# A change to a kernel

A Trainium2 kernel in Tile. Each change is traced through the code before it is run; then its result is given, and at the end why.

## The inputs

From the reference program:

~~~python
D_MODEL = 1024
BATCH = 1
SEQ = 256
DEPTH = 2
D_FF = 2816
CHUNK = 128
A_GROUPS = 4
A_GROUP_CH = 128
A_HALF = A_GROUPS * A_GROUP_CH
N_HEADS = 8
HEAD_DIM = 64
ATT_W = N_HEADS * HEAD_DIM
IDX_HEADS = 8
IDX_DIM = 64
TOPK_MAX = 256
Q_BLOCK = 128
ROPE_THETA = 10000.0
EPS = 1e-6
SPLIT_SIZES = (A_HALF, A_HALF, ATT_W, ATT_W, ATT_W, IDX_HEADS * IDX_DIM, IDX_DIM, IDX_HEADS, D_MODEL, D_MODEL)
SPLIT_POINTS = tuple(int(v) for v in np.cumsum(SPLIT_SIZES)[:-1])
N_IN = int(sum(SPLIT_SIZES))
N_HEADS_2 = 4
BRANCH_WIDTH = N_HEADS_2 * HEAD_DIM
N_BRANCHES = 4
RMS_EPS = 1e-6
DSW_PATTERNS = ((128, 1), (512, 4), (2048, 16))
MLA_Q_RANK = 192
MLA_KV_RANK = 128
MLA_NOPE_DIM = 64
MLA_ROPE_DIM = 32
MLA_V_DIM = 64
NSA_CMP_BLOCK = 32
NSA_CMP_STRIDE = 16
NSA_CMP_HIDDEN = 128
NSA_SEL_BLOCK = 64
NSA_TOP_N = 16
NSA_WINDOW = 512
NSA_KV_DIM = 64
NSA_FORCE_SCORE = 1e9
N_ALIBI_HEADS = 8
D_IN = sum(w for _, w in IN_SPLITS)
_drawn_inputs = setup_inputs
def setup_inputs(seed=0):
    out = dict(first_inputs(seed))
    for name, value in second_inputs(seed + 1).items():
        if name != "x":
            out[name + "_2"] = value
    return out
def setup_inputs(seed=0):
    import zlib
    import numpy as np
    out = dict(_drawn_inputs(seed))
    spreads = {}
    factors = {'b_gate': 7.769,
     'gmlp_ln_g': 4.687,
     'gmlp_ln_b': 8.0,
     'mla_q_norm_2': 8.0,
     'mla_kv_norm_2': 7.045,
     'nsa_pos_2': 4.08,
     'nsa_b1_2': 8.0,
     'nsa_b2_2': 8.0,
     'b_merge_2': 8.0}
    for name, (base, spread) in spreads.items():
        noise = np.random.default_rng([zlib.crc32(name.encode()), seed]).standard_normal(out[name].shape)
        drawn = base * np.exp(spread * noise) if base else spread * noise
        out[name] = __import__('jax').numpy.asarray(drawn.astype(out[name].dtype))
    for name, factor in factors.items():
        out[name] = (out[name] * factor).astype(out[name].dtype)
    return out
~~~

## The kernel

This version passes the check below. Parts that the changes do not touch are left out, as marked.

~~~python
import math
from contextlib import ExitStack
import numpy as np
import concourse.bass as bass
import concourse.tile as tile
from concourse import mybir
F32 = mybir.dt.float32
F32R = mybir.dt.float32r
BF16 = mybir.dt.bfloat16
AF = mybir.ActivationFunctionType
ALU = mybir.AluOpType
AX = mybir.AxisListType
D = 1024
T = 256
P = 128
DFF = 2816
DEPTH = 2
EPS = 1e-6
NEG = -1e30
PICKED = -2e38
CH = 2048
R = np.arange
def _tiles(k):
    return [(a, min(P, k - a)) for a in range(0, k, P)]
def _block_chunks(out, key, name, idx, rows, cols):
    per = CH // len(cols)
    if per >= len(rows) > 4:
        per = 4
# ... lines 29 to 55 left out
def _plan():
    out = []
    k8 = _tiles(D)
    def ffn(s, l):
        for b in range(11):
            cols = np.concatenate([b * 256 + R(256), DFF + b * 256 + R(256)])
            _block_chunks(out, (s, l, "gu", b), f"ffn{s}_w_gu", (l,), k8, cols)
        for cb in range(2):
# ... lines 64 to 66 left out
        for n, cols in L1_BLOCKS:
            _block_chunks(out, ("m", l, n), "w_in", (l,), k8, cols)
        for cb in range(2):
            _block_chunks(out, ("m", l, "pa", cb), "w_pa", (l,), _tiles(512), cb * 512 + R(512))
            _block_chunks(out, ("m", l, "pb", cb), "w_pb", (l,), _tiles(512), cb * 512 + R(512))
        for cb in range(2):
# ... lines 73 to 75 left out
        for n, cols in L2_BLOCKS:
# ... lines 77 to 84 left out
        for cb in range(2):
            _block_chunks(out, ("s", l, "out", cb), "w_out_2", (l,), k8, cb * 512 + R(512))
    return out
PLAN = _plan()
def _pack_weights(inputs):
    flat = np.empty(sum(P * len(rows) * len(cols) for _, _, _, rows, cols in PLAN), np.float32)
    at = 0
    for _, name, idx, rows, cols in PLAN:
# ... lines 93 to 108 left out
def _tables():
# ... lines 110 to 114 left out
    mult = (dist <= 128) * 1 + (dist % 4 == 0) * 1 + (dist % 16 == 0) * 1
# ... lines 116 to 119 left out
    t = R(T).reshape(2, P).T
    dc = t[:, :, None] - (R(15) * 16 + 31)[None, None, :]
    tcmp = np.stack([np.where(dc >= 0, -float(c) * dc, NEG) for c in sc], axis=2)
    strict = np.zeros((P, 384))
    strict[:, :P] = np.where(i[:, None] < i[None, :], 0.0, NEG)
    strict[:, 256:] = strict[:, :P]
# ... lines 126 to 132 stand in the diff
    n = -(-v.shape[-1] // P)
    if n * P != v.shape[-1]:
        v = np.concatenate([v, np.zeros(n * P - v.shape[-1], v.dtype)])
    return v.reshape(n, P).T
def _pack_cols(inp):
    parts = []
    for l in range(DEPTH):
        for n in ("ffn1_norm", "mix_norm", "ffn2_norm", "norm_g_2", "mla_q_norm_2", "mla_kv_norm_2"):
            parts.append((f"{n}{l}", _cols(inp[n][l])))
        parts.append((f"bs{l}", inp["gmlp_b_s"][l].T))
        parts.append((f"b1{l}", inp["nsa_b1_2"][l].T))
        parts.append((f"b2k{l}", np.concatenate([inp["nsa_b2_2"][l, 0]] * 2)[:, None]))
        pos = inp["nsa_pos_2"][l].reshape(2, 16, P)
        parts.append((f"pos{l}", np.concatenate([pos[0].T, pos[1].T], axis=1)))
        w2 = inp["nsa_w2_2"][l]
# ... lines 148 to 154 stand in the diff
    def __getitem__(self, k):
        return self.tiles[k // 2][:, k % 2]
class K:
    def __init__(self, nc, tc, ctx, t, cols_at, tabs_at, stop):
        self.nc, self.tc, self.t, self.stop = nc, tc, t, stop
        self.cols_at, self.tabs_at = cols_at, tabs_at
        pool = lambda n, b, **k: ctx.enter_context(tc.tile_pool(name=n, bufs=b, **k))
        self.const = pool("const", 1)
        self.w = pool("w", 4)
        self.s = pool("s", 2)
        self.big = pool("big", 1)
# ... lines 166 to 168 left out
        at = 0
        for i, (key, _, _, rows, cols) in enumerate(PLAN):
# ... lines 171 to 173 left out
        self.ready = {}
        self.n = 0
    def acc(self):
        self.n += 1
        return self.psA.tile([P, 512], F32, tag="acc", name=f"acc{self.n}")
    def misc(self):
        self.n += 1
        return self.psB.tile([P, 512], F32, tag="misc", name=f"misc{self.n}")
# ... lines 182 to 190 stand in the diff
    def col(self, name):
        a, n = self.cols_at[name]
        return self.cols[:, a:a + n]
    def tab(self, name):
# ... lines 195 to 201 stand in the diff
        i = self.next_chunk
        if i >= len(PLAN):
            return
        self.next_chunk += 1
        key, _, _, rows, cols = PLAN[i]
        n = len(rows) * len(cols)
# ... lines 208 to 223 stand in the diff
        while self.next_chunk <= min(i + self.AHEAD, len(PLAN) - 1):
            self.emit_chunk()
        return self.ready.pop(key)
    def chunks(self, key):
        c = 0
        while key + (c,) in self.pos:
            yield c, PLAN[self.pos[key + (c,)][0]]
            c += 1
    def gemm(self, key, xh, xl):
        nc = self.nc
        plan = list(self.chunks(key))
        nk = sum(len(p[3]) for _, p in plan)
        N = len(plan[0][1][4])
# ... lines 237 to 249 stand in the diff
        nc = self.nc
        m = len(parts[0])
# ... lines 252 to 258 stand in the diff
        tmp = self.tl([P, 2], "rt", 2)
        if m == 2:
            nc.gpsimd.tensor_tensor(tmp, ss[:, 0], ss[:, 1], op=ALU.add)
        else:
            tmp = ss[:, 0]
        ms = self.tl([P, 2], "rm", 2)
# ... lines 265 to 281 stand in the diff
                g = gain[:, j + kk:j + kk + 1]
                nc.scalar.activation(xh[:, kk], v[:, kk], AF.Copy, scale=g)
                nc.vector.scalar_tensor_tensor(xl[:, kk], v[:, kk], g, xh[:, kk].bitcast(F32),
                                               op0=ALU.mult, op1=ALU.subtract)
        else:
            nc.scalar.activation(xh, v, AF.Copy, scale=scale)
            nc.vector.scalar_tensor_tensor(xl, v, scale, xh.bitcast(F32), op0=ALU.mult, op1=ALU.subtract)
        return xh, xl
    def heads_t(self, src, n=4, rows=P, scales=(1.0, 1.0)):
        nc = self.nc
        out = []
        for j in range(0, n, 2):
            tp = self.misc()
# ... lines 295 to 314 stand in the diff
                    nc.vector.tensor_tensor(y, ps[t], x[t][cb], op=ALU.add)
                new[t][cb] = y
        return new
    def softmax_pv(self, t, nh, score, bias, scale, v, y_of):
        nc = self.nc
        nk = P * (t + 1)
        mx = self.tl([P, nh], f"mx{nh}", 3)
        sums = self.tl([P, nh], f"sm{nh}", 4)
        order = [h for g in range(0, nh, 4) for h in (g, g + 2, g + 1, g + 3)]
        sb = {}
        for j in range(0, nh, 2):
            ps = self.misc().rearrange("p (h k) -> p h k", h=2)
# ... lines 327 to 333 stand in the diff
                                               scale=-scale, scalar=3e38, accum_out=mx[:, h:h + 1])
        for h in order:
            nc.scalar.activation(sb[h], sb[h], AF.Exp, bias=mx[:, h:h + 1], scale=-1.0, accum_out=sums[:, h:h + 1])
        blocks = [(h, kt) for h in order for kt in range(t + 1)]
        for b0 in range(0, len(blocks), 4):
            tp = self.misc()
# ... lines 340 to 346 stand in the diff
        rs = self.tl([P, nh], f"rs{nh}", 4)
        nc.vector.reciprocal(rs, sums)
        return rs
    def rope(self, dst, src, r, table, t, nh, d):
        nc = self.nc
        half = d // 2
        tb = table.rearrange("p (t c) -> p t c", t=2)[:, t]
# ... lines 354 to 361 stand in the diff
        return a, b
    def ffn(self, x, s, l):
        nc = self.nc
        xh, xl = self.norm_t(x, self.col(f"ffn{s}_norm{l}"))
        r = self.rrms(x, D)
        ah, al = Pairs([]), Pairs([])
        for b in range(11):
            ps = self.gemm((s, l, "gu", b), xh, xl)
            a = []
            for t in range(2):
                sg = self.t1("sg")
# ... lines 373 to 376 left out
            h, lo = self.split_pair(lambda k, t: a[t][:, (k % 2) * P:(k % 2 + 1) * P], None, 2 * b)
# ... lines 378 to 380 left out
    def mixer1(self, x, l):
        nc = self.nc
        xh, xl = self.norm_t(x, self.col(f"mix_norm{l}"))
        r = self.rrms(x, D)
        rt = lambda t: r[:, t:t + 1]
        big = self.big
# ... lines 387 to 398 stand in the diff
        for t in range(2):
            a, b = self.rope(None, ps[t].rearrange("p (h d) -> p h d", d=64), rt(t), rope64, t, 5, 64)
            nc.vector.tensor_add(qi[t][:, 0:4], a[:, 0:4], b[:, 0:4])
            nc.vector.tensor_add(ki[t], a[:, 4:5].to_broadcast([P, 2, 64]), b[:, 4:5].to_broadcast([P, 2, 64]))
        ps = self.gemm(("m", l, "qib"), xh, xl)
# ... lines 404 to 415 left out
        bias = []
        for t in range(2):
            nk = P * (t + 1)
            cz = causal[:, (1 - t) * P:]
            sc = None
            for j0, s in ((0, 0), (0, 1), (2, 0), (2, 1)):
                ps2 = self.misc().rearrange("p (s k) -> p s k", s=2)[:, :, :nk]
                sl = slice(s * 64, (s + 1) * 64)
# ... lines 424 to 430 stand in the diff
                    new = self.t1("sc")
                    nc.vector.scalar_tensor_tensor(new[:, :nk], rl[:, j, :nk], wi[:, t, h:h + 1],
                                                   cz if sc is None else sc, op0=ALU.mult, op1=ALU.add)
                    sc = new[:, :nk]
            for _ in range(8):
                m8 = self.tl([P, 8], "m8", 2)
# ... lines 437 to 441 left out
            nc.vector.tensor_scalar(drop[:, :nk], sc, 0.5 * PICKED, NEG, op0=ALU.is_gt, op1=ALU.mult)
            bt = self.t1("bias")
            nc.vector.tensor_add(bt[:, :nk], drop[:, :nk], cz)
            bias.append(bt[:, :nk])
        def roped(name):
            ps = self.gemm(("m", l, name), xh, xl)
# ... lines 448 to 454 stand in the diff
        q = roped("q")
        qt = self.heads_t(lambda j, t: q[t][:, 2 * j:2 * j + 2])
        k = roped("k")
        kt_ = self.heads_t(lambda j, t: k[t][:, 2 * j:2 * j + 2])
        u, va, v = [], [], []
# ... lines 460 to 466 stand in the diff
        for t in range(2):
            st = self.tl([P, 6], "bn", 2)
            nc.vector.bn_stats(st, va[t])
            mv = self.tl([P, 2], "mv", 2)
            nc.vector.bn_aggr(mv, st)
            ve = self.tl([P, 1], "ve", 2)
# ... lines 473 to 488 stand in the diff
                                               op0=ALU.add, op1=ALU.mult)
            ya.append(y)
        yb = []
        for t in range(2):
            yps = self.misc()
            def score(h, o, t=t):
                s = slice(64 * (h % 2), 64 * (h % 2) + 64)
                nc.tensor.matmul(o, qt[h // 2][s, t * P:(t + 1) * P], kt_[h // 2][s, :P * (t + 1)],
                                 start=True, stop=True)
# ... lines 498 to 518 stand in the diff
        for cb in range(2):
# ... lines 520 to 538 stand in the diff
    def mixer2(self, x, l, first):
        nc = self.nc
        big = self.big
        if first:
            g = self.tl([P, 8], "fg", 1)
            nc.vector.tensor_mul(g, self.col("norm_g_2" + str(l)), self.col("final_norm"))
            xh, xl = self.norm_t(x, g)
            r1 = self.rrms(x, D)
            fn = [self.bcast_row(self.t["final_norm"][c * 512:(c + 1) * 512], 512, "fn") for c in range(2)]
# ... lines 548 to 554 stand in the diff
            r2 = self.rrms(x, D)
            r = self.tl([P, 2], "r12", 1)
            nc.gpsimd.tensor_tensor(r, r1, r2, op=ALU.mult)
        else:
            xh, xl = self.norm_t(x, self.col("norm_g_2" + str(l)))
            r = self.rrms(x, D)
# ... lines 561 to 576 stand in the diff
            src = ps[t][:, 364:492].rearrange("p (c d) -> p c d", c=2)
            nc.scalar.activation(z, src[:, :, None, :].to_broadcast([P, 2, 2, 64]), AF.Copy, scale=rt(t))
            kv2.append(z)
        rq = self.rrms([[p0[t][:, :192]] for t in range(2)], 192)
        rkv = self.rrms([[p0[t][:, 192:320]] for t in range(2)], 128)
        tq = self.misc()
        for t in range(2):
            nc.tensor.transpose(tq[:, t * P:(t + 1) * P], p0[t][:, 0:128], self.ident)
        for t in range(2):
            nc.tensor.transpose(tq[:64, T + t * P:T + (t + 1) * P], p0[t][:, 128:192], self.ident)
        tk = self.misc()
# ... lines 588 to 594 stand in the diff
        nc.scalar.activation(ckt, tk[:, :T], AF.Copy, scale=kg[:, 0:1])
        bq, bk, bv = [], [], []
        rope32 = self.tab("rope32")
        for t in range(2):
            sl = slice(t * P, (t + 1) * P)
            pq = self.misc()[:, :384]
            nc.tensor.matmul(pq, cqt[:, 0, sl], uq[0], start=True, stop=False)
# ... lines 602 to 614 stand in the diff
            nc.vector.tensor_add(y[:, :, 64:], a.to_broadcast([P, 4, 32]), b.to_broadcast([P, 4, 32]))
            bk.append(y)
            y = self.t1("bv")
            nc.scalar.activation(y, pk[:, 256:], AF.Copy, scale=rkv[:, t:t + 1])
            bv.append(y)
        bqt = self.heads_t(lambda j, t: bq[t][:, j], rows=96)
        bkt = self.heads_t(lambda j, t: bk[t][:, j], rows=96)
# ... lines 622 to 626 left out
        hid = self.tl([P, 2, 16], "hid", 1)
        hps = self.misc()
        for c in range(2):
            blk = self.t1("blk", (P, 16, 15))
            for par in range(2):
                s = slice(par * 64, par * 64 + 64)
# ... lines 633 to 639 stand in the diff
                                 start=(q == 0), stop=(q == 15))
        for c in range(2):
            nc.vector.tensor_scalar(hid[:, c, :15], hps[:, c * 16:c * 16 + 15], self.col(f"b1{l}")[:, c:c + 1], None,
                                    op0=ALU.add)
        h15 = hid[:, :, :15]
        t1 = self.tl([P, 2, 15], "ge1", 1)
        nc.vector.tensor_mul(t1, h15, h15)
        t2 = self.tl([P, 2, 15], "ge2", 1)
        nc.vector.tensor_scalar(t2, t1, 0.044715, 1.0, op0=ALU.mult, op1=ALU.add)
# ... lines 649 to 651 left out
        nc.scalar.activation(t4, t3, AF.Tanh, scale=math.sqrt(2.0 / math.pi))
# ... lines 653 to 662 left out
        kct = self.tl([P, 15], "kct", 1)
        nc.vector.tensor_scalar(kct, cps[:, 0:15], self.col(f"b2k{l}")[:, 0:1], None, op0=ALU.add)
        for h in range(4):
            s = slice(32 * h, 32 * h + 32)
            nc.vector.tensor_tensor(self.vblk[s, h * 64:(h + 1) * 64], cps[s, 64:128], b2v[s], op=ALU.add)
# ... lines 668 to 674 stand in the diff
            nc.scalar.activation(z[:, 0], ps[t][:, 448:512], AF.Copy, scale=rt(t))
            nc.scalar.activation(z[:, 1], ps[t][:, 384:448], AF.Copy, scale=rt(t))
            ksd.append(z)
        cqk = self.heads_t(lambda j, t: ksd[t] if j == 3 else p1[t][:, (0, 128, 384)[j]:(128, 256, 512)[j]])
        def qk_t(name, qscale):
# ... lines 680 to 686 stand in the diff
        sg = {}
# ... lines 688 to 703 stand in the diff
        def plain(i, score, bias, scale, v):
            out = []
            for t in range(2):
                yps = self.misc()
                rs = self.softmax_pv(t, 4, lambda h, o, t=t: score(h, o, t),
                                     lambda h, t=t: bias(h)[:, (1 - t) * P:], scale, v,
                                     lambda h, yps=yps: yps[:, h * 64:(h + 1) * 64])
# ... lines 711 to 723 left out
        tcmp = self.tab("tcmp").rearrange("p (t h n) -> p t h n", t=2, h=4)
        yc = []
        for t in range(2):
            tsl = slice(t * P, (t + 1) * P)
            gc = self.tl([P, 4, 3], "gc", 2)
            gth = self.tl([P, 12], "gct", 2)
# ... lines 730 to 732 left out
            for s in range(2):
                sps = self.misc()
                sl = slice(64 * s, 64 * s + 64)
# ... lines 736 to 759 left out
            parts = [(oc, rc)]
            for b in range(2):
                yps = self.misc()
# ... lines 763 to 766 left out
                rs = self.softmax_pv(t, 4, score, lambda h, t=t: tcc[:, h, (1 - t) * P:], 0.125,
                                     lambda h, kt, b=b: p1[kt][:, 256 + b * 64:320 + b * 64],
                                     lambda h, yps=yps: yps[:, h * 64:(h + 1) * 64])
# ... lines 770 to 783 left out
            nc.vector.tensor_mul(y, total, sg[2, t])
            yc.append(y)
        finish(2, yc)
        aqk = qk_t("aqk", 1.0)
# ... lines 788 to 833 stand in the diff
        mh, ml = Pairs([]), Pairs([])
        m = [[None, None], [None, None]]
        for what, i in MERGE_ORDER:
            for cb in range(2):
                if what == "m":
# ... lines 839 to 862 stand in the diff
    def run(self):
        nc, t = self.nc, self.t
        x = [[None, None], [None, None]]
# ... lines 866 to 879 stand in the diff
        self.negones = self.const.tile([P, P], F32, name="negones")
        nc.gpsimd.memset(self.negones, -1.0)
# ... lines 882 to 888 stand in the diff
        nc.gpsimd.memset(self.vblk, 0.0)
        self.pcmp = []
        for i in range(2):
            y = self.const.tile([P, 4, 32], F32, name=f"pcmp{i}")
            nc.gpsimd.memset(y, 0.0)
            self.pcmp.append(y)
# ... lines 895 to 900 left out
        lo, hi = self.stop
        if lo:
            first = [i for i, p in enumerate(PLAN) if p[0][:2] == STEP_KEYS[lo]][0]
            self.next_chunk = first
        for s in steps[lo:hi]:
            x = s(x)
        out = t["out"][0]
        if hi == len(steps):
            r = self.rrms(x, D)
# ... lines 910 to 916 stand in the diff
            for c in range(2):
# ... lines 918 to 920 left out
def build(inputs, stop=(0, 8)):
    import concourse.bacc as bacc
    inp = {n: np.asarray(a) for n, a in inputs.items()}
    tabs, cols = _tables(), _pack_cols(inp)
    tabs_at, cols_at = {}, {}
    for parts, at in ((tabs, tabs_at), (cols, cols_at)):
# ... lines 927 to 930 left out
    w1 = inp["nsa_w1_2"].reshape(DEPTH, 2, 16, P, P).transpose(0, 1, 3, 2, 4).reshape(DEPTH, 2, P, 16 * P)
# ... lines 932 to 954 left out
~~~

## The check

Each version is built for the chip and then run in the instruction-level simulator with its race detector on. The run must end, and the outputs must be finite and agree with the reference within bounds. A version can fail by a data race, a semaphore race, a deadlock, NaN or inf, wrong values, a read of memory that it has not written, or a refusal by the build. The simulator fills memory that was never written with NaN and refuses most reads of bytes that still belong to an earlier tile. Tile gives a tile its slot at its first write; tiles of one tag take their slots in the order in which the code first writes them, while other ready work may be reordered; a deadlock over slots is found when the kernel is built.

## Change 1, to the kernel above

~~~diff
--- before.py
+++ after.py
@@ -126,7 +126,7 @@
     tri = np.where(i[:, None] >= i[None, :], -1.0, 0.0)
     parts = [("ident", np.eye(P)), ("causal", causal), ("rope64", _rope_table(64).reshape(P, -1)),
              ("rope32", _rope_table(32).reshape(P, -1)), ("ta", ta.reshape(P, -1)), ("tc", tc.reshape(P, -1)),
-             ("tcmp", tcmp.reshape(P, -1)), ("strict", strict), ("tri", tri)]
+             ("tcmp", tcmp.reshape(P, -1)), ("tri", tri), ("strict", strict)]
     return [(n, np.ascontiguousarray(a.reshape(P, -1), dtype=np.float32)) for n, a in parts]
 def _cols(v):
     v = np.asarray(v)
@@ -148,7 +148,10 @@
         parts.append((f"w2{l}", np.concatenate([w2[0], w2[0], w2[1]], axis=1)))
     parts.append(("final_norm", _cols(inp["final_norm"])))
     return parts
-N2, N1 = 38, 12
+STORE = {"x": 6, "xt": 8, "m": 11, "e": 11, "g": 11, "a": 7, "mg": 4}
+N1 = 14
+SPLIT = 1024
+NRAW, NSPLIT = 3, 3
 class Pairs:
     def __init__(self, tiles):
         self.tiles = tiles
@@ -182,9 +185,9 @@
     def tl(self, shape, tag, bufs=2, dt=F32, pool=None):
         self.n += 1
         return (pool or self.s).tile(shape, dt, tag=tag, name=f"{tag}_{self.n}", bufs=bufs)
-    def t2(self, name, shape=(P, 512), dt=F32):
+    def t2(self, name, role, shape=(P, 512), dt=F32):
         self.n += 1
-        return self.big.tile(list(shape), dt, tag="t2", name=f"{name}_{self.n}", bufs=N2)
+        return self.big.tile(list(shape), dt, tag=role, name=f"{name}_{self.n}", bufs=STORE[role])
     def t1(self, name, shape=(P, 256), dt=F32):
         self.n += 1
         return self.big.tile(list(shape), dt, tag="t1", name=f"{name}_{self.n}", bufs=N1)
@@ -195,7 +198,7 @@
         a, n = self.tabs_at[name]
         return self.tabs[:, a:a + n]
     def bcast_row(self, src, n, name):
-        x = self.t2(name, (P, n))
+        x = self.t2(name, "e", (P, n))
         self.nc.gpsimd.dma_start(x, bass.AP(tensor=src.tensor, offset=src.offset, ap=[[0, P], [1, n]]))
         return x
     def emit_chunk(self):
@@ -208,16 +211,23 @@
         at = self.pos[key][1]
         nc = self.nc
         with self.tc.high_priority():
-            raw = self.w.tile([P, CH], F32, tag="raw", name=f"raw{i}", bufs=4)
+            raw = self.w.tile([P, CH], F32, tag="raw", name=f"raw{i}", bufs=NRAW)
             src = self.t["weights"]
             nc.sync.dma_start(raw[:, :n], bass.AP(tensor=src.tensor, offset=src.offset + at, ap=[[n, P], [1, n]]))
-            hi = self.w.tile([P, CH], F32R, tag="hi", name=f"hi{i}", bufs=4)
-            lo = self.w.tile([P, CH], F32R, tag="lo", name=f"lo{i}", bufs=4)
-            nc.scalar.activation(hi[:, :n], raw[:, :n], AF.Copy)
-            nc.vector.tensor_sub(lo[:, :n], raw[:, :n], hi[:, :n].bitcast(F32))
-        shape = dict(k=len(rows))
-        self.ready[key] = (hi[:, :n].rearrange("p (k c) -> p k c", **shape),
-                           lo[:, :n].rearrange("p (k c) -> p k c", **shape))
+            per = max(1, SPLIT // len(cols))
+            parts = []
+            for k0 in range(0, len(rows), per):
+                k1 = min(k0 + per, len(rows))
+                m = (k1 - k0) * len(cols)
+                x = raw[:, k0 * len(cols):k1 * len(cols)]
+                hi = self.w.tile([P, SPLIT], F32R, tag="hi", name=f"hi{i}_{k0}", bufs=NSPLIT)
+                lo = self.w.tile([P, SPLIT], F32R, tag="lo", name=f"lo{i}_{k0}", bufs=NSPLIT)
+                nc.scalar.activation(hi[:, :m], x, AF.Copy)
+                nc.vector.tensor_sub(lo[:, :m], x, hi[:, :m].bitcast(F32))
+                for k in range(k1 - k0):
+                    sl = slice(k * len(cols), (k + 1) * len(cols))
+                    parts.append((hi[:, sl], lo[:, sl]))
+        self.ready[key] = parts
     AHEAD = 3
     def take(self, key):
         i = self.pos[key][0]
@@ -237,13 +247,12 @@
         ps = [self.acc()[:, :N] for _ in range(2)]
         k = 0
         for c, (_, _, _, rows, _) in plan:
-            hi, lo = self.take(key + (c,))
-            for j in range(len(rows)):
+            for hi, lo in self.take(key + (c,)):
                 for t in range(2):
                     sl = slice(t * P, (t + 1) * P)
-                    nc.tensor.matmul(ps[t], xh[k][:, sl], hi[:, j], start=(k == 0), stop=False)
-                    nc.tensor.matmul(ps[t], xh[k][:, sl], lo[:, j], start=False, stop=False)
-                    nc.tensor.matmul(ps[t], xl[k][:, sl], hi[:, j], start=False, stop=(k == nk - 1))
+                    nc.tensor.matmul(ps[t], xh[k][:, sl], hi, start=(k == 0), stop=False)
+                    nc.tensor.matmul(ps[t], xh[k][:, sl], lo, start=False, stop=False)
+                    nc.tensor.matmul(ps[t], xl[k][:, sl], hi, start=False, stop=(k == nk - 1))
                 k += 1
         return ps
     def rrms(self, parts, width, mult=None):
@@ -252,7 +261,7 @@
         ss = self.tl([P, m, 2], "ss", 2)
         for c in range(m):
             for t in range(2):
-                junk = self.t2("junk")
+                junk = self.t2("junk", "a")
                 x = parts[t][c]
                 nc.scalar.activation(junk[:, :x.shape[-1]], x, AF.Square, accum_out=ss[:, c, t:t + 1])
         r = self.tl([P, 2], "r", 3)
@@ -265,17 +274,17 @@
         nc.gpsimd.tensor_scalar(ms, tmp, 1.0 / width, EPS, op0=ALU.mult, op1=ALU.add)
         nc.gpsimd.tensor_tensor(r, ms, self.neghalf, op=ALU.pow)
         return r
-    def split_t(self, src, gain, nk, scale=1.0):
-        hl = [self.split_pair(src, gain, j, scale) for j in range(0, nk, 2)]
+    def split_t(self, src, gain, nk, scale=1.0, role="m"):
+        hl = [self.split_pair(src, gain, j, scale, role) for j in range(0, nk, 2)]
         return Pairs([h for h, _ in hl]), Pairs([l for _, l in hl])
-    def split_pair(self, src, gain, j, scale=1.0):
+    def split_pair(self, src, gain, j, scale=1.0, role="m"):
         nc = self.nc
         tp = self.misc()
         for kk in range(2):
             for t in range(2):
                 nc.tensor.transpose(tp[:, kk * T + t * P:kk * T + (t + 1) * P], src(j + kk, t), self.ident)
-        xh = self.t2("xh", (P, 2, T), F32R)
-        xl = self.t2("xl", (P, 2, T), F32R)
+        xh = self.t2("xh", {"n": "m"}.get(role, role), (P, 2, T), F32R)
+        xl = self.t2("xl", {"m": "e", "n": "m"}.get(role, role), (P, 2, T), F32R)
         v = tp.rearrange("p (k t) -> p k t", k=2)
         if gain is not None:
             for kk in range(2):
@@ -295,20 +304,20 @@
             for kk in range(2):
                 for t in range(2):
                     nc.tensor.transpose(tp[:rows, kk * T + t * P:kk * T + (t + 1) * P], src(j + kk, t), self.ident)
-            y = self.t2("ht", (P, 2, T))
+            y = self.t2("ht", "g", (P, 2, T))
             nc.scalar.activation(y[:rows], tp[:rows].rearrange("p (k t) -> p k t", k=2), AF.Copy,
                                  scale=scales[j // 2])
             out.append(y)
         return Pairs(out)
     def norm_t(self, x, gain):
-        return self.split_t(lambda k, t: x[t][k // 4][:, (k % 4) * P:(k % 4 + 1) * P], gain, 8)
+        return self.split_t(lambda k, t: x[t][k // 4][:, (k % 4) * P:(k % 4 + 1) * P], gain, 8, role="xt")
     def residual(self, x, key, xh, xl, half):
         nc = self.nc
         new = [[None, None], [None, None]]
         for cb in range(2):
             ps = self.gemm(key + (cb,), xh, xl)
             for t in range(2):
-                y = self.t2("x")
+                y = self.t2("x", "x")
                 if half:
                     nc.vector.scalar_tensor_tensor(y, ps[t], 0.5, x[t][cb], op0=ALU.mult, op1=ALU.add)
                 else:
@@ -327,7 +336,7 @@
             two = list(enumerate(order[j:j + 2]))
             for n, h in two:
                 score(h, ps[:, n, :nk])
-            y = self.t2("sb", (P, 2, T))
+            y = self.t2("sb", "a", (P, 2, T))
             for n, h in two:
                 sb[h] = y[:, n, :nk]
                 nc.vector.tensor_tensor_reduce(sb[h], ps[:, n, :nk], bias(h), op0=ALU.add, op1=ALU.min,
@@ -340,7 +349,7 @@
             four = blocks[b0:b0 + 4]
             for n, (h, kt) in enumerate(four):
                 nc.tensor.transpose(tp[:, n * P:(n + 1) * P], sb[h][:, kt * P:(kt + 1) * P], self.ident)
-            pt = self.t2("pt")
+            pt = self.t2("pt", "a")
             nc.scalar.activation(pt, tp, AF.Copy)
             for n, (h, kt) in enumerate(four):
                 nc.tensor.matmul(y_of(h), pt[:, n * P:(n + 1) * P], v(h, kt), start=(kt == 0), stop=(kt == t))
@@ -354,8 +363,8 @@
         c = tb[:, None, :d].to_broadcast([P, nh, d])
         s1 = tb[:, None, d:d + half].to_broadcast([P, nh, half])
         s2 = tb[:, None, d + half:].to_broadcast([P, nh, half])
-        a = self.t2("ra", (P, nh, d))
-        b = self.t2("rb", (P, nh, d))
+        a = self.t2("ra", "e", (P, nh, d)) if d == 64 else self.tl([P, nh, d], "ra", 2)
+        b = self.t2("rb", "e", (P, nh, d)) if d == 64 else self.tl([P, nh, d], "rb", 2)
         nc.vector.scalar_tensor_tensor(a, src, r, c, op0=ALU.mult, op1=ALU.mult)
         nc.vector.scalar_tensor_tensor(b[:, :, :half], src[:, :, half:], r, s1, op0=ALU.mult, op1=ALU.mult)
         nc.vector.scalar_tensor_tensor(b[:, :, half:], src[:, :, :half], r, s2, op0=ALU.mult, op1=ALU.mult)
@@ -387,12 +396,12 @@
         rope64 = self.tab("rope64")
         lng = self.bcast_row(self.t["gmlp_ln_g"][l], 512, "lng")
         lnb = self.bcast_row(self.t["gmlp_ln_b"][l], 512, "lnb")
-        wst = self.t2("wst", (P, 4, P))
+        wst = self.t2("wst", "a", (P, 4, P))
         nc.gpsimd.dma_start(wst, self.t["wst"][l])
-        wsm = self.t2("wsm", (P, 4, P))
+        wsm = self.t2("wsm", "a", (P, 4, P))
         nc.gpsimd.affine_select(wsm, wst, pattern=[[0, 4], [1, P]], compare_op=ALU.is_ge, fill=0.0,
                                 base=0, channel_multiplier=-1)
-        qi = [self.t2("qi", (P, 8, 64)) for _ in range(2)]
+        qi = [self.t2("qi", "g", (P, 8, 64)) for _ in range(2)]
         ki = [self.t1("ki", (P, 2, 64)) for _ in range(2)]
         wi = self.tl([P, 2, 8], "wi", 1)
         ps = self.gemm(("m", l, "qia"), xh, xl)
@@ -424,7 +433,7 @@
                 for j in range(2):
                     nc.tensor.matmul(ps2[:, j], qit[j0 + j][sl, t * P:(t + 1) * P], kit[sl, :nk],
                                      start=True, stop=True)
-                rl = self.t2("rl", (P, 2, T))
+                rl = self.t2("rl", "a", (P, 2, T))
                 nc.scalar.activation(rl[:, :, :nk], ps2, AF.Relu)
                 for j in range(2):
                     h = 2 * (j0 + j) + s
@@ -448,7 +457,7 @@
             out = []
             for t in range(2):
                 a, b = self.rope(None, ps[t].rearrange("p (h d) -> p h d", d=64), rt(t), rope64, t, 8, 64)
-                y = self.t2("qr", (P, 8, 64))
+                y = self.t2("qr", "g", (P, 8, 64))
                 nc.vector.tensor_add(y, a, b)
                 out.append(y)
             return out
@@ -460,7 +469,7 @@
         for name, out, f in (("u", u, AF.Gelu_apprx_tanh), ("va", va, AF.Gelu_apprx_tanh), ("v", v, AF.Copy)):
             ps = self.gemm(("m", l, name), xh, xl)
             for t in range(2):
-                y = self.t2(name)
+                y = self.t2(name, "g" if name == "v" else "e")
                 nc.scalar.activation(y, ps[t], f, scale=rt(t))
                 out.append(y)
         ya = []
@@ -473,16 +482,16 @@
             nc.gpsimd.tensor_scalar(ve, mv[:, 1:2], EPS, None, op0=ALU.add)
             rs = self.tl([P, 1], "lr", 2)
             nc.gpsimd.tensor_tensor(rs, ve, self.neghalf[:, :1], op=ALU.pow)
-            vn = self.t2("vn")
+            vn = self.t2("vn", "e")
             nc.vector.tensor_scalar(vn, va[t], mv[:, 0:1], rs, op0=ALU.subtract, op1=ALU.mult)
-            vg = self.t2("vg")
+            vg = self.t2("vg", "e")
             nc.vector.tensor_mul(vg, vn, lng)
-            vb = self.t2("vb")
+            vb = self.t2("vb", "e")
             nc.vector.tensor_add(vb, vg, lnb)
             mx = self.misc()
             for g in range(4):
                 nc.tensor.matmul(mx[:, g * P:(g + 1) * P], wsm[:, g], vb[:, g * P:(g + 1) * P], start=True, stop=True)
-            y = self.t2("ya")
+            y = self.t2("ya", "e")
             for g in range(4):
                 sl = slice(g * P, (g + 1) * P)
                 nc.vector.scalar_tensor_tensor(y[:, sl], mx[:, sl], self.col(f"bs{l}")[:, g:g + 1], u[t][:, sl],
@@ -498,21 +507,21 @@
             rs = self.softmax_pv(t, 8, score, lambda h, t=t: bias[t], 0.125,
                                  lambda h, kt: v[kt][:, h * 64:(h + 1) * 64],
                                  lambda h, yps=yps: yps[:, h * 64:(h + 1) * 64])
-            y = self.t2("yb")
+            y = self.t2("yb", "g")
             nc.vector.tensor_tensor(y.rearrange("p (h d) -> p h d", h=8), yps.rearrange("p (h d) -> p h d", h=8),
                                     rs[:, :, None].to_broadcast([P, 8, 64]), op=ALU.mult)
             yb.append(y)
         cut = lambda y: (lambda j, t: y[t][:, j * P:(j + 1) * P])
-        yah, yal = self.split_t(cut(ya), None, 4)
-        ybh, ybl = self.split_t(cut(yb), None, 4)
+        yah, yal = self.split_t(cut(ya), None, 4, role="n")
+        ybh, ybl = self.split_t(cut(yb), None, 4, role="n")
         th = {}
         for i in (0, 2, 1, 3):
             bg = self.bcast_row(self.t["b_gate"][l, i * 512:(i + 1) * 512], 512, "bg")
             ps = self.gemm(("m", l, f"g{i}"), xh, xl)
             for t in range(2):
-                z = self.t2("gz")
+                z = self.t2("gz", "e")
                 nc.vector.scalar_tensor_tensor(z, ps[t], rt(t), bg, op0=ALU.mult, op1=ALU.add)
-                g = self.t2("g")
+                g = self.t2("g", "e")
                 nc.scalar.activation(g, z, AF.Tanh, scale=0.5)
                 th[i, t] = g
         mh, ml = Pairs([]), Pairs([])
@@ -520,19 +529,19 @@
             pa = self.gemm(("m", l, "pa", cb), yah, yal)
             m = []
             for t in range(2):
-                y = self.t2("mp")
+                y = self.t2("mp", "a")
                 nc.vector.scalar_tensor_tensor(y, th[cb, t], 1.0, pa[t], op0=ALU.add, op1=ALU.mult)
                 m.append(y)
             pb = self.gemm(("m", l, "pb", cb), ybh, ybl)
             mm = []
             for t in range(2):
-                y = self.t2("mq")
+                y = self.t2("mq", "a")
                 nc.vector.scalar_tensor_tensor(y, th[2 + cb, t], 1.0, pb[t], op0=ALU.add, op1=ALU.mult)
-                z = self.t2("mg")
+                z = self.t2("mg", "mg")
                 nc.vector.tensor_add(z, m[t], y)
                 mm.append(z)
             for j in range(0, 4, 2):
-                h, lo = self.split_pair(lambda k, t: mm[t][:, k * P:(k + 1) * P], None, j, 0.5)
+                h, lo = self.split_pair(lambda k, t: mm[t][:, k * P:(k + 1) * P], None, j, 0.5, "n")
                 mh.tiles.append(h)
                 ml.tiles.append(lo)
         return self.residual(x, ("m", l, "out"), mh, ml, False)
@@ -548,7 +557,7 @@
             new = [[None, None], [None, None]]
             for c in range(2):
                 for t in range(2):
-                    y = self.t2("x")
+                    y = self.t2("x", "x")
                     nc.vector.scalar_tensor_tensor(y, x[t][c], r1[:, t:t + 1], fn[c], op0=ALU.mult, op1=ALU.mult)
                     new[t][c] = y
             x = new
@@ -561,16 +570,18 @@
         rt = lambda t: r[:, t:t + 1]
         rh = self.tl([P, 2], "rh", 1)
         nc.vector.tensor_scalar(rh, r, 0.5, None, op0=ALU.mult)
-        uq = [self.t2("uq", (P, 384)) for _ in range(2)]
+        uq = [self.t2("uq", "e", (P, 384)) for _ in range(2)]
         nc.gpsimd.dma_start(uq[0], self.t["uq"][l, 0:P])
         nc.gpsimd.dma_start(uq[1][:64], self.t["uq"][l, P:192])
-        ukv = self.t2("ukv")
+        ukv = self.t2("ukv", "e")
         nc.gpsimd.dma_start(ukv, self.t["ukv"][l])
-        b2v = self.bcast_row(self.t["nsa_b2_2"][l, 1], 64, "b2v")
+        b2v = self.tl([P, 64], "b2v", 1)
+        src = self.t["nsa_b2_2"][l, 1]
+        nc.gpsimd.dma_start(b2v, bass.AP(tensor=src.tensor, offset=src.offset, ap=[[0, P], [1, 64]]))
         ps = self.gemm(("s", l, "p0"), xh, xl)
         p0, kv2 = [], []
         for t in range(2):
-            y = self.t2("p0", (P, 364))
+            y = self.t2("p0", "g", (P, 364))
             nc.scalar.activation(y, ps[t][:, :364], AF.Copy, scale=rt(t))
             p0.append(y)
             z = self.t1("kv2", (P, 2, 2, 64))
@@ -588,7 +599,7 @@
         for t in range(2):
             nc.tensor.transpose(tk[:, t * P:(t + 1) * P], p0[t][:, 192:320], self.ident)
         qg, kg = self.col(f"mla_q_norm_2{l}"), self.col(f"mla_kv_norm_2{l}")
-        cqt = self.t2("cqt", (P, 2, T))
+        cqt = self.t2("cqt", "g", (P, 2, T))
         nc.scalar.activation(cqt[:, 0], tq[:, :T], AF.Copy, scale=qg[:, 0:1])
         nc.scalar.activation(cqt[:64, 1], tq[:64, T:], AF.Copy, scale=qg[:64, 1:2])
         ckt = self.t1("ckt")
@@ -602,13 +613,13 @@
             nc.tensor.matmul(pq, cqt[:64, 1, sl], uq[1][:64], start=False, stop=True)
             pk = self.misc()
             nc.tensor.matmul(pk, ckt[:, sl], ukv, start=True, stop=True)
-            y = self.t2("bq", (P, 4, 96))
+            y = self.t2("bq", "g", (P, 4, 96))
             pq4 = pq.rearrange("p (h d) -> p h d", h=4)
             nc.scalar.activation(y[:, :, :64], pq4[:, :, :64], AF.Copy, scale=rq[:, t:t + 1])
             a, b = self.rope(None, pq4[:, :, 64:], rq[:, t:t + 1], rope32, t, 4, 32)
             nc.vector.tensor_add(y[:, :, 64:], a, b)
             bq.append(y)
-            y = self.t2("bk", (P, 4, 96))
+            y = self.t2("bk", "g", (P, 4, 96))
             nc.scalar.activation(y[:, :, :64], pk[:, :256].rearrange("p (h d) -> p h d", h=4), AF.Copy,
                                  scale=rkv[:, t:t + 1])
             a, b = self.rope(None, p0[t][:, 320:352].rearrange("p (h d) -> p h d", h=1), 1.0, rope32, t, 1, 32)
@@ -633,7 +644,7 @@
                 base = tpc[s, c * T + par:c * T + par + 1]
                 src = bass.AP(tensor=base.tensor, offset=base.offset, ap=[list(base.ap[0]), [2, 16], [16, 15]])
                 nc.vector.tensor_tensor(blk[s], src, pos[s, c, :, None].to_broadcast([64, 16, 15]), op=ALU.add)
-            w1 = self.w.tile([P, CH], F32, tag="raw", name=f"w1_{l}{c}", bufs=4)
+            w1 = self.w.tile([P, CH], F32, tag="raw", name=f"w1_{l}{c}", bufs=NRAW)
             nc.sync.dma_start(w1, self.t["w1"][l, c])
             for q in range(16):
                 nc.tensor.matmul(hps[:, c * 16:c * 16 + 15], w1[:, q * P:(q + 1) * P], blk[:, q],
@@ -668,7 +679,7 @@
         ps = self.gemm(("s", l, "p1"), xh, xl)
         p1, ksd = [], []
         for t in range(2):
-            y = self.t2("p1")
+            y = self.t2("p1", "g")
             nc.scalar.activation(y, ps[t], AF.Copy, scale=rt(t))
             p1.append(y)
             z = self.t1("ksd", (P, 2, 64))
@@ -680,7 +691,7 @@
             ps = self.gemm(("s", l, name), xh, xl)
             rows = []
             for t in range(2):
-                y = self.t2("qk")
+                y = self.t2("qk", "g")
                 nc.scalar.activation(y, ps[t], AF.Copy, scale=rt(t))
                 rows.append(y)
             return self.heads_t(lambda j, t: rows[t][:, j * P:(j + 1) * P], scales=(qscale, 1.0))
@@ -688,16 +699,16 @@
         for n, name in enumerate(("gab", "gcd")):
             ps = self.gemm(("s", l, name), xh, xl)
             for t in range(2):
-                th = self.t2("gth")
+                th = self.t2("gth", "e")
                 nc.scalar.activation(th, ps[t], AF.Tanh, scale=rh[:, t:t + 1])
-                g = self.t2("ggx")
+                g = self.t2("ggx", "e")
                 nc.scalar.activation(g, ps[t], AF.Copy, scale=rt(t))
-                y = self.t2("sg")
+                y = self.t2("sg", "g")
                 nc.vector.scalar_tensor_tensor(y, th, 1.0, g, op0=ALU.add, op1=ALU.mult)
                 sg[2 * n, t], sg[2 * n + 1, t] = y[:, :256], y[:, 256:]
         yt = {}
         def finish(i, y):
-            yt[i] = self.split_t(lambda k, t: y[t][:, k * P:(k + 1) * P], None, 2, 0.5)
+            yt[i] = self.split_t(lambda k, t: y[t][:, k * P:(k + 1) * P], None, 2, 0.5, "n")
         h4 = lambda a: a.rearrange("p (h d) -> p h d", h=4)
         causal = self.tab("causal")
         ta, tcc = h4(self.tab("ta")), h4(self.tab("tc"))
@@ -788,46 +799,47 @@
         ps = self.gemm(("s", l, "adv"), xh, xl)
         adv = []
         for t in range(2):
-            y = self.t2("adv")
+            y = self.t2("adv", "g")
             nc.scalar.activation(y, ps[t], AF.Copy, scale=rt(t))
             adv.append(y)
         plain(0, score_a, lambda h: ta[:, h], 0.125, lambda h, kt: adv[kt][:, h * 64:(h + 1) * 64])
         dqk = qk_t("dqk", 0.125)
-        yps = [self.misc() for _ in range(2)]
-        e = [self.t2("de", (P, 384)) for _ in range(4)]
-        ln = [self.t2("dl", (P, 384)) for _ in range(4)]
-        zs = []
-        for h in range(4):
-            s = slice(64 * (h % 2), 64 * (h % 2) + 64)
-            z = self.acc()[:, :384]
-            kh, qh = dqk[2 + h // 2][s], dqk[h // 2][s]
-            nc.tensor.matmul(z, self.identb, self.strictb, start=True, stop=True, skip_group_check=True)
-            nc.tensor.matmul(z[:, :T], kh[:, :P], qh, start=False, stop=True, skip_group_check=True)
-            nc.tensor.matmul(z[:, T:], kh[:, P:], qh[:, P:], start=False, stop=True, skip_group_check=True)
-            ab = self.t2("dab", (P, 384))
-            nc.scalar.activation(ab, z, AF.Abs)
-            nc.scalar.activation(e[h], ab, AF.Exp, scale=-1.0)
-            zs.append(z)
-        for h in range(4):
-            nc.scalar.activation(ln[h], e[h], AF.Ln, bias=1.0)
-        for h in range(4):
-            z = zs[h]
-            sp = self.t2("dsp", (P, 384))
-            nc.vector.scalar_tensor_tensor(sp, z, 0.0, ln[h], op0=ALU.max, op1=ALU.add)
-            nc.tensor.matmul(z[:, :T], self.tab("tri"), sp[:, :T], start=False, stop=True, skip_group_check=True)
-            nc.tensor.matmul(z[:, P:T], self.negones, sp[:, T:], start=False, stop=True, skip_group_check=True)
-            nc.tensor.matmul(z[:, T:], self.tab("tri"), sp[:, T:], start=False, stop=True, skip_group_check=True)
-            a = self.t2("dat", (P, 384))
-            nc.scalar.activation(a, z, AF.Exp)
-            hs = slice(h * 64, (h + 1) * 64)
-            vs = [adv[kt][:, 256 + h * 64:320 + h * 64] for kt in range(2)]
-            nc.tensor.matmul(yps[0][:, hs], a[:, :P], vs[0], start=True, stop=True)
-            nc.tensor.matmul(yps[1][:, hs], a[:, P:T], vs[0], start=True, stop=False)
-            nc.tensor.matmul(yps[1][:, hs], a[:, T:], vs[1], start=False, stop=True)
+        yps = self.misc().rearrange("p (t c) -> p t c", t=2)
+        tri = self.tab("tri")
+        for h0 in range(0, 4, 2):
+            e, zs = {}, {}
+            for h in (h0, h0 + 1):
+                s = slice(64 * (h % 2), 64 * (h % 2) + 64)
+                z = self.misc()[:, :384]
+                kh, qh = dqk[2 + h // 2][s], dqk[h // 2][s]
+                nc.tensor.matmul(z, self.identb, self.strictb, start=True, stop=True, skip_group_check=True)
+                nc.tensor.matmul(z[:, :T], kh[:, :P], qh, start=False, stop=True, skip_group_check=True)
+                nc.tensor.matmul(z[:, T:], kh[:, P:], qh[:, P:], start=False, stop=True, skip_group_check=True)
+                ab = self.t2("dab", "a", (P, 384))
+                nc.scalar.activation(ab, z, AF.Abs)
+                e[h] = self.t2("de", "a", (P, 384))
+                nc.scalar.activation(e[h], ab, AF.Exp, scale=-1.0)
+                zs[h] = z
+            for h in e:
+                nc.scalar.activation(e[h], e[h], AF.Ln, bias=1.0)
+            for h in e:
+                z = zs[h]
+                sp = self.t2("dsp", "a", (P, 384))
+                nc.vector.scalar_tensor_tensor(sp, z, 0.0, e[h], op0=ALU.max, op1=ALU.add)
+                nc.tensor.matmul(z[:, :T], tri, sp[:, :T], start=False, stop=True, skip_group_check=True)
+                nc.tensor.matmul(z[:, P:T], self.negones, sp[:, T:], start=False, stop=True, skip_group_check=True)
+                nc.tensor.matmul(z[:, T:], tri, sp[:, T:], start=False, stop=True, skip_group_check=True)
+                a = self.t2("dat", "a", (P, 384))
+                nc.scalar.activation(a, z, AF.Exp)
+                hs = slice(h * 64, (h + 1) * 64)
+                vs = [adv[kt][:, 256 + h * 64:320 + h * 64] for kt in range(2)]
+                nc.tensor.matmul(yps[:, 0, hs], a[:, :P], vs[0], start=True, stop=True)
+                nc.tensor.matmul(yps[:, 1, hs], a[:, P:T], vs[0], start=True, stop=False)
+                nc.tensor.matmul(yps[:, 1, hs], a[:, T:], vs[1], start=False, stop=True)
         yd = []
         for t in range(2):
             y = self.t1("y3")
-            nc.vector.tensor_tensor(y, yps[t][:, :256], sg[3, t], op=ALU.mult)
+            nc.vector.tensor_tensor(y, yps[:, t], sg[3, t], op=ALU.mult)
             yd.append(y)
         finish(3, yd)
         th = {}
@@ -839,24 +851,24 @@
                     bm = self.bcast_row(self.t["b_merge_2"][l, i, cb * 512:(cb + 1) * 512], 512, "bg")
                     ps = self.gemm(("s", l, "merge", i, cb), xh, xl)
                     for t in range(2):
-                        z = self.t2("gz")
+                        z = self.t2("gz", "e")
                         nc.vector.scalar_tensor_tensor(z, ps[t], rt(t), bm, op0=ALU.mult, op1=ALU.add)
-                        g = self.t2("th")
+                        g = self.t2("th", "e")
                         nc.scalar.activation(g, z, AF.Tanh, scale=0.5)
                         th[i, cb, t] = g
                     continue
                 ps = self.gemm(("s", l, "branch", i, cb), *yt[i])
                 for t in range(2):
-                    y = self.t2("mp")
+                    y = self.t2("mp", "a")
                     nc.vector.scalar_tensor_tensor(y, th[i, cb, t], 1.0, ps[t], op0=ALU.add, op1=ALU.mult)
                     if m[cb][t] is not None:
-                        z = self.t2("mg")
+                        z = self.t2("mg", "mg")
                         nc.vector.tensor_add(z, m[cb][t], y)
                         y = z
                     m[cb][t] = y
                 if i == BRANCH_ORDER[-1]:
                     for j in range(0, 4, 2):
-                        h, lo = self.split_pair(lambda k, t: m[cb][t][:, k * P:(k + 1) * P], None, j, 0.5)
+                        h, lo = self.split_pair(lambda k, t: m[cb][t][:, k * P:(k + 1) * P], None, j, 0.5, "n")
                         mh.tiles.append(h)
                         ml.tiles.append(lo)
         return self.residual(x, ("s", l, "out"), mh, ml, False)
@@ -866,14 +878,17 @@
         xin = t["x"][0]
         for c in range(2):
             for i in range(2):
-                y = self.t2("x")
+                y = self.t2("x", "x")
                 nc.scalar.dma_start(y, xin[i * P:(i + 1) * P, c * 512:(c + 1) * 512])
                 x[i][c] = y
-        self.tabs = self.const.tile([P, t["tabs"].shape[1]], F32, name="tabs")
+        nt = t["tabs"].shape[1] - 384
+        self.tabs = self.const.tile([P, nt], F32, name="tabs")
         nc.gpsimd.dma_start(self.tabs[:, :P], t["tabs"][:, :P])
         self.cols = self.const.tile([P, t["cols"].shape[1]], F32, name="cols")
         nc.scalar.dma_start(self.cols, t["cols"])
-        nc.gpsimd.dma_start(self.tabs[:, P:], t["tabs"][:, P:])
+        nc.gpsimd.dma_start(self.tabs[:, P:], t["tabs"][:, P:nt])
+        strict = self.t2("strict", "a", (P, 384))
+        nc.gpsimd.dma_start(strict, t["tabs"][:, nt:])
         self.ident = self.tabs[:, :P]
         self.neghalf = self.const.tile([P, 2], F32, name="neghalf")
         nc.gpsimd.memset(self.neghalf, -0.5)
@@ -882,7 +897,7 @@
         self.identb = self.const.tile([P, P], BF16, name="identb")
         nc.vector.tensor_copy(self.identb, self.ident)
         self.strictb = self.const.tile([P, 384], BF16, name="strictb")
-        nc.vector.tensor_copy(self.strictb, self.tab("strict"))
+        nc.vector.tensor_copy(self.strictb, strict)
         self.hidv = self.const.tile([P, 4, 32], F32, name="hidv")
         nc.gpsimd.memset(self.hidv, 0.0)
         self.vblk = self.const.tile([P, 256], F32, name="vblk")
@@ -910,7 +925,7 @@
             for c in range(2):
                 fn = self.bcast_row(t["final_norm_g_2"][c * 512:(c + 1) * 512], 512, "fn")
                 for i in range(2):
-                    y = self.t2("oo")
+                    y = self.t2("oo", "e")
                     nc.vector.scalar_tensor_tensor(y, x[i][c], r[:, i:i + 1], fn, op0=ALU.mult, op1=ALU.mult)
                     nc.sync.dma_start(out[i * P:(i + 1) * P, c * 512:(c + 1) * 512], y)
         else:
~~~

### Trace

1. Hunks in order.
   - `_tables`: `tri` and `strict` swap places.
   - Constants: `N2` goes. `STORE` gives slots per role (x 6, xt 8, m 11, e 11, g 11, a 7, mg 4), and `N1` becomes 14, `SPLIT` 1024, `NRAW` and `NSPLIT` 3.
   - `t2`: tag becomes the role. `bcast_row`: role `e`.
   - `emit_chunk`: `raw` on 3 slots, `hi`/`lo` in [P, 1024] pieces on 3 slots. `gemm` walks (hi, lo) pairs.
   - `rrms`, `split_pair`, `heads_t`, `norm_t`, `residual`, `softmax_pv`, `rope`: roles.
   - mixer1: roles. mixer2: roles, `b2v` to the small pool, `w1` on `NRAW`.
   - Branch d: `z` and one shared `yps` from `misc`, heads in twos, `Ln` in place.
   - Merge: `mp` in `a`, `mg` in `mg`, splits with role `n`.
   - `run`: `tabs` shortened by 384 columns, `strict` loaded into an `a` tile. `oo` in `e`.

2. Tables. Does every reader still find its bytes? `nt = t["tabs"].shape[1] - 384`, and `strict` is [P, 384] and now last, so `t["tabs"][:, nt:]` is exactly `strict`. `tri` ends at `nt`, inside `self.tabs`. `strictb` is copied from the new tile after its DMA, which Tile orders. No printed line still calls `self.tab("strict")`.

3. Weight pieces. For 512 columns and 4 rows, `per` = 2, so pieces hold 1024 elements: exactly `SPLIT`. For 492 columns, 2 rows make 984. With 264 columns, `per` = 3 and 3 rows give 792. Every piece fits. `parts` keeps row order, so `xh[k]` meets row k, and `k == nk - 1` still lands on the last pair.

4. Can `hi` on 3 slots jam when `AHEAD = 3` requests up to 8 pieces before the matmuls of chunk i? The first writes go in order: i piece 0, i piece 1, i+1 piece 0. The next waits for i piece 0, which is freed by matmuls that need nothing from later pieces. Other ready work may pass, so the queue drains. `raw` i+3 waits for `raw` i, freed once its own pieces are split.

5. `w1` shares tag `raw`. After `p0`, the ahead chunks c+1 to c+3 may hold all 3 raws. With chunk c consumed, c+1's two pieces find `hi` slots and raw c+1 frees, which serves `w1` for c = 0. Its 16 matmuls need only `blk` and `hps`, and then its own slot serves c = 1. No cycle appears in the printed lines.

6. Roles `x`, `xt`, `m`, `e` around the ffn and mixer1. `norm_t` makes 4 pairs times two tiles: 8 of `xt`. `residual` holds 4 old `x` plus 2 new for cb 0: 6. By cb 1 the old cb 0 tiles are read and free. The ffn keeps 11 `m` and 11 `e` until its down gemm: exactly both counts. In mixer1's last gate, six held `g`, one `bg`, then `gz`, `g`, `gz`, `g` give at most 11 of `e`, even if neither `gz` were freed. `ya` and `yb` splits hold 8 of `m`; the last loop adds up to 8 with role `n`. Is that beyond 11? For cb 0 four more are written after both `pa` and `pb` of cb 0, making 12 live, since `yah, yal, ybh, ybl` are all read again by cb 1. The loop `for j in range(0, 4, 2)` makes two pairs of h and lo per cb, hence 4 tiles. The twelfth `m` tile waits for a release.

7. Is that wait circular? The twelfth write is `lo` of the second pair at cb 0. The releases available are the `yah`/`ybh` tiles, last read by the cb 1 `pa` and `pb` gemms. Those need `acc` banks and weight pieces, not the twelfth tile. Transposes feeding it sit in `misc` and only hold a bank. Later work may overtake, so cb 1's gemms run, release 8 tiles, and the twelfth proceeds. cb 1's own `mp`/`mq` and `mg` fit: 4 `mg` across both cb. The suspicion closes.

8. Role `a`: `softmax_pv` with 8 heads keeps 4 `sb` plus a passing `pt`; branch d keeps two `ab`, two `e`, then `sp` and `a`, with `ab` dying at its Exp. Each fits in 7.

9. Branch d's banks. One `yps` and two `z` are 3 `misc` tiles; the pool sizes are in left-out lines. Does a start in the shared `yps` bank spoil an open group? The Trainium skill's PSUM page says a first matmul clears written bits of the whole bank in its quadrants. For each head, `yps[:, 0, hs]` closes in one matmul, then `yps[:, 1, hs]` opens and is finished by the next line. The following head starts only behind that in the printed sequence, and cleared bits keep their data. `Ln` in place reads and writes on one engine element for element, and `sp` reads it afterwards.

10. mixer2's merge and tag `mg`, `bufs=STORE["mg"]` = 4. Lines: `z = self.t2("mg", "mg")`, `nc.vector.tensor_add(z, m[cb][t], y)`, `m[cb][t] = y` after `y = z`. There are four branches: `finish(i, y)` fills `yt` up to index 3, and `N_BRANCHES = 4`. By hand:
    - First branch: `m[cb][t] is not None` is false, so the four sums are `a` tiles. mg live: 0.
    - Second branch: cb 0 t 0, cb 0 t 1, cb 1 t 0, cb 1 t 1 each write a new `mg`. mg live: 4, and the `a` tiles are released.
    - Third branch, cb 0 t 0: `z` is the fifth `mg`.

11. Which of the four can be released before that fifth write? Each is read next by its own add in the third branch. `m[0][0]` is read by the very instruction that first writes the fifth tile. The other three are read by adds that write the sixth, seventh and eighth `mg` tiles, which must come after the fifth in tag order. The `split_pair` reads occur only for `i == BRANCH_ORDER[-1]`, after the third branch. So the add needs a slot that only its own completion, or adds behind it, would free. Unlike step 7, no other ready work releases one. The old code had 38 shared slots there.

12. Space: `t2` roles total 58 × 2 KiB = 116 KiB against 76; `w` falls from 96 to 48 KiB and `t1` grows by 2. The total does not grow.

13. Forecast: the fifth `mg` tile waits on itself on every schedule in the third branch of mixer2's merge, so the build should report a slot deadlock. The `g` counts and `MERGE_ORDER`'s effect on `e` rest partly on left-out lines and would at most add another fault of the same kind.

Verdict before the run: it deadlocks (chance of passing: 4 in 100).

### Result

The version deadlocked.

~~~text
DeadlockException: Deadlock detected!
Tile mg_1492_11337 (needed by I-11338, InstTensorTensor from kernel.py::866) is waiting for a slot of tag 'mg' of pool 'big' (bufs=4); all of that tag's slots are held by mg_1466_11129, mg_1468_11133, mg_1472_11161, mg_1474_11165.
Tile mp_1517_11453 (needed by I-11454, InstTensorScalarPtr from kernel.py::863) is waiting for a slot of tag 'a' of pool 'big' (bufs=7); all of that tag's slots are held by mp_1491_11335, mp_1493_11339, mp_1497_11367, mp_1499_11371, mp_1503_11399, mp_1505_11403, mp_1515_11449.
Tile hi235_2_11383 (needed by I-11385, InstActivation from kernel.py::225) is waiting for a slot of tag 'hi' of pool 'w' (bufs=3); all of that tag's slots are held by hi234_0_11347, hi234_2_11351, hi235_0_11379.
Tile raw238_11511 (needed by I-11512, InstDMACopy from kernel.py::216) is waiting for a slot of tag 'raw' of pool 'w' (bufs=3); all of that tag's slots are held by raw235_11377, raw236_11427, raw237_11477.
If the tiles on a line above must be live at the same time, raise bufs= for their tag or give some of them another tag.
  line 967, in kernel: nc, feed = build(inputs)
  line 962, in build: with tile.TileContext(nc) as tc, ExitStack() as ctx:
~~~

## Trying a fix

Steps 10 and 11 found it: `mg_1492`, the third branch's first sum, finds all 4 `mg` slots held by `mg_1466`, `mg_1468`, `mg_1472` and `mg_1474`. The change's `"mg": 4` lacks one slot for the handover; the other three waits follow from it.

~~~diff
--- before.py
+++ after.py
@@ -149,5 +149,5 @@
     parts.append(("final_norm", _cols(inp["final_norm"])))
     return parts
-STORE = {"x": 6, "xt": 8, "m": 11, "e": 11, "g": 11, "a": 7, "mg": 4}
+STORE = {"x": 6, "xt": 8, "m": 11, "e": 11, "g": 11, "a": 7, "mg": 5}
 N1 = 14
 SPLIT = 1024
~~~

With 5 slots the fifth sum is written beside the four old ones; its add then frees `m[0][0]` for the sixth, and so on through branch four. The slot costs 2 KiB per partition, less than the change saved by the printed sizes. In the last branch, 8 split tiles plus the last `yt` pair make 10 of 11 `m`. A later fault hidden by this one remains the main risk, and a small one. Chance of passing: 88 in 100.

The patched version passed the check.

The run confirms that a fifth `mg` slot lets the build order every sum of both layers, and that the outputs agree; the patched version was not run on a chip. The patch cures the fault, adds no order and keeps every role. It gives up 2 KiB per partition of the space saved. The run does not measure how much room is left in SBUF or in the other tags.

## Why change 1 failed

A tile takes its slot at its first write, tiles of one tag are first written in code order, and a slot returns only after its tile's last access. In `nc.vector.tensor_add(z, m[cb][t], y)` the old sum is an input of the write that needs the new slot, so a tag that holds n live running sums, each written as a new tile from the old one, needs at least n + 1 slots. This comes from Tile's slot rules. In the first kernel `t2` drew all of these from 38 shared slots, which left room for `z`.

On a chip. The build stops while the instructions are being ordered, so no program exists and nothing reaches a chip.

The trace in hindsight. Steps 10 and 11 decided it.

The patched version keeps the role `n` splits, so the twelfth `m` tile over 11 slots (steps 6 and 7) is settled as no deadlock. The `hi`, `raw` and `w1` sharing of steps 4 and 5 and the table swap of step 2 are unchanged there and pass too. Step 3's 264 columns, step 6's down gemm and step 9's `misc` count rest on left-out lines.

To carry over. When a shared tag is split into small per-role tags, check each running sum written as a new tile from the old one: if the live sums already fill the tag, the next add waits for a slot that only it or later writes of that tag can free.
